# A change to a kernel

A Trainium2 kernel in Tile. Each change is traced through the code before it is run; then its result is given, and at the end why.

## The inputs

From the reference program:

~~~python
D_MODEL = 1024
BATCH = 1
SEQ = 512
DEPTH = 2
CTX_LEN = 256
GRID_W = 64
N_EVEN = (DEPTH + 1) // 2
N_ODD = DEPTH // 2
EPS = 1e-6
RET_HEADS = 4
RET_HEAD_DIM = D_MODEL // 8
RET_W = RET_HEADS * RET_HEAD_DIM
RET_CHUNK = 128
ROPE_BASE = 10000.0
ROPE_PAIRS = (RET_HEAD_DIM // 8, 3 * RET_HEAD_DIM // 16, 3 * RET_HEAD_DIM // 16)
CONV_CH = D_MODEL // 2
CONV_K = 31
EVEN_IN = 4 * RET_W + 2 * CONV_CH
EVEN_MIX = RET_W + CONV_CH
POOL_CH = D_MODEL // 2
POOL_WINDOWS = (2, 4, 8, 16)
POOL_GROUPS = len(POOL_WINDOWS)
POOL_GC = POOL_CH // POOL_GROUPS
SG_CH = D_MODEL // 2
SG_GROUPS = 4
SG_GC = SG_CH // SG_GROUPS
SG_CHUNK = 128
ODD_IN = POOL_CH + 2 * SG_CH
ODD_MIX = POOL_CH + SG_CH
D_FF = ((8 * D_MODEL // 3 + 255) // 256) * 256
kernel_name = 'hybrid_retention_conformer_pool_gmlp_prefix_dit'
_first_inputs = setup_inputs
_narrow_inputs = setup_inputs
~~~

The reference program's inputs, by name, type and shape:

~~~text
x: float32 [1, 512, 1024]
c: float32 [1, 1024]
ctx: float32 [1, 256, 1024]
c_ctx: float32 [1024]
ada_w: float32 [2, 1024, 6144]
ada_b: float32 [2, 6144]
norm_w: float32 [2, 2, 1024]
even_w_in: float32 [1, 1024, 3072]
even_w_out: float32 [1, 1024, 1024]
ret_decay_logit: float32 [1, 2, 4]
conv_dw_w: float32 [1, 31, 512]
conv_ln_w: float32 [1, 512]
conv_ln_b: float32 [1, 512]
odd_w_in: float32 [1, 1024, 1536]
odd_w_out: float32 [1, 1024, 1024]
pool_w: float32 [1, 4, 128, 128]
pool_scale: float32 [1, 512]
sg_ln_w: float32 [1, 512]
sg_ln_b: float32 [1, 512]
sg_w: float32 [1, 4, 128, 128]
sg_b: float32 [1, 4, 128]
ffn_w_gate: float32 [2, 1024, 2816]
ffn_w_up: float32 [2, 1024, 2816]
ffn_w_down: float32 [2, 2816, 1024]
final_norm_w: float32 [1024]
~~~

## The kernel

This version passes the check below. Parts that the changes do not touch are left out, as marked.

~~~python
from contextlib import ExitStack
import numpy as np
import concourse.bass as bass
import concourse.tile as tile
from concourse import mybir
from concourse._compat import with_exitstack
F32 = mybir.dt.float32
F32R = mybir.dt.float32r
BF16 = mybir.dt.bfloat16
AF = mybir.ActivationFunctionType
ALU = mybir.AluOpType
P = 128
D = 1024
KD = 8
T = 512
C = 256
NH = 4
CONV_K = 31
DFF = 2816
EPS = 1e-6
WINDOWS = (2, 4, 8, 16)
GRID_W = 64
# ... lines 23 to 29 stand in the diff
Q_AT = (5, 6, 6, 7)
Q_REST = (0.1, 0.1, 0.2, 0.2)
G_AT = (12.0, 17.0, 22.0, 27.0)
CTX_AT = (30.0, 34.0) + tuple(43.0 + 1.8 * i for i in range(8))
CSS_AT = 26.0
LW_AT = 42.0
DX_AT = (80.0, 84.0, 88.0, 92.0)
# ... lines 37 to 40 left out
AR_BUFS = 3
ADA_AHEAD = 6
PUT_DMA = range(4, 8)
WAYS = ((19, None), (20, "slots"), (21, "slots"), (22, "f"), (23, None))
R0_AT = 4.0
PREP_D = ((0, 1), (0, 4), (1, 4))
N0 = 5
# ... lines 48 to 54 stand in the diff
PREPARED = 3
AT_ONCE = 4
LATE = 2
SIDE = 5
SIDE_FIRST = 1
SIDE_EACH = 2
# ... lines 61 to 70 stand in the diff
V_FIN = 128
V_CLW = 136
V_CLB = 140
V_PSC = 144
V_CW = 148
V_N = 272
K_ID = 0
K_EDGE = 128
K_LW = 154
# ... lines 80 to 86 left out
        lo = np.clip(t - left, 0, T - 1)
        hi = np.clip(t + right, 0, T - 1)
# ... lines 89 to 91 left out
def shape_constants():
# ... lines 93 to 106 left out
    def angles(ps, pr, pc):
        parts = []
        for q, n in zip((ps, pr, pc), PAIRS):
            freq = np.float32(10000.0) ** (-np.arange(n, dtype=np.float32) / np.float32(n))
            parts.append(q[:, None].astype(np.float32) * freq[None, :].astype(np.float32))
        return np.concatenate(parts, -1).astype(np.float32)
# ... lines 113 to 124 left out
class Plan:
    INTO = {"PE": 0.29, "DVE": 0.13, "ACT": 0.13, "POOL": 0.2, "DMA": 1.4}
    def __init__(self):
        self.on = False
        self.inside = False
        self.agenda = []
        self.filler = []
        self.lead = 0.3
        self.table = None
        self.before = {}
    def begin(self):
        self.on = True
# ... lines 137 to 141 left out
        self.begun = set()
        self.pending = set()
        self.table = None
    def keys(self, ap):
        o = ap.offset % 1024
        return [(ap.name, b) for b in range(o // 128, (o + max(1, ap.free_size()) - 1) // 128 + 1)]
    def ready(self, *aps):
        return max((self.written.get(k, 0.0) for a in aps for k in self.keys(a)), default=0.0)
    def start(self, eng, ins, out=None):
        r = self.ready(*ins)
        if out is not None:
            r = max(r, self.read.get(self.before.get(out.name), 0.0))
        return max(self.free[eng], r + self.INTO[eng] if r else 0.0)
    def run(self, eng, us, ins, out):
        if not self.on:
            return
        at = self.start(eng, ins, out)
# ... lines 159 to 163 left out
        end = at + us
        self.free[eng] = end
        for k in self.keys(out):
            self.written[k] = end
        self.begun.add(out.name)
# ... lines 169 to 172 left out
        self.agenda.sort(key=lambda e: e[0])
# ... lines 174 to 209 left out
def trunk_kernel(ctx: ExitStack, tc: tile.TileContext, A, out: bass.AP):
    nc = tc.nc
    const = ctx.enter_context(tc.tile_pool(name="const", bufs=1))
    xres = ctx.enter_context(tc.tile_pool(name="xres", bufs=1))
    wraw = ctx.enter_context(tc.tile_pool(name="wraw", bufs=4))
    whl = ctx.enter_context(tc.tile_pool(name="whl", bufs=5))
# ... lines 216 to 218 left out
    banks = {"g": list(range(8))}
    held = [None] * 8
    cnt = [0]
    def nm(s):
        cnt[0] += 1
        return f"{s}{cnt[0]}"
    def slot(dt=F32, cols=T):
        return act.tile([P, cols], dt, name=nm("a"), tag="act")
# ... lines 227 to 230 left out
        plan.before[t.name], held[b] = held[b], t.name
        return t
    def by_use(bs):
        return sorted(bs, key=lambda b: plan.read.get(held[b], 1e9 if held[b] in plan.begun else 0.0))
# ... lines 235 to 241 left out
    gate = []
    def noted(op, fixed=0.06):
        def f(**kw):
            latest[0] = op(**kw).ins
            us = fixed + kw["in0"].free_size() / 945
            dve[0] += us
            plan.run("DVE", us, [v for n, v in kw.items() if hasattr(v, "free_size") and n != "out"], kw["out"])
        return f
    def pooled(op):
        def f(**kw):
            op(**kw)
            us = 0.35 if "in0" in kw and "in1" not in kw else 0.3 + 0.165 * kw["out"].free_size()
            plan.run("POOL", us, [v for n, v in kw.items() if hasattr(v, "free_size") and n != "out"], kw["out"])
        return f
    def ACT(**kw):
        last_act[0] = nc.scalar.activation(**kw).ins
        table = kw["func"] if kw["func"] in (AF.Exp, AF.Silu, AF.Gelu, AF.Sigmoid) else None
        more = [kw[n] for n in ("scale", "bias") if hasattr(kw.get(n), "free_size")]
        us = 0.1 + kw["in_"].free_size() / 1200 + 0.09 * len(more) + (1.3 if table and table != plan.table else 0.0)
        if plan.on:
            plan.table = table or plan.table
        plan.run("ACT", us, [kw["in_"]] + more, kw["out"])
# ... lines 264 to 270 left out
        nc.tensor.matmul(ps, L, R, start=start, stop=stop)
        plan.run("PE", us, (L, R), ps)
    def add_dma(out, in_):
        nc.gpsimd.dma_start(out=out, in_=in_, accum_op=ALU.add)
        if plan.on:
            plan.free["POOL"] = plan.start("POOL", (out, in_)) + 1.04
        plan.run("DMA", 0.1 + 4.2 * in_.free_size() / 1024, (out, in_), out)
    TT = noted(nc.vector.tensor_tensor)
# ... lines 279 to 282 left out
    vec = const.tile([P, V_N], F32, name="vec")
# ... lines 284 to 302 left out
    cbx = const.tile([P, D], F32, name="cbx")
    filler = []
    pace = {"rate": 0.0, "due": 0.0, "place": False, "lead": LEAD}
    def place(piece):
        at = latest[0]
# ... lines 308 to 314 left out
    def tick(us):
# ... lines 316 to 324 left out
        elif filler:
            pace["due"] += us * pace["rate"]
            while filler and pace["due"] >= filler[0][0]:
                cost, piece = filler.pop(0)
# ... lines 329 to 334 left out
        agenda.sort(key=lambda e: e[0])
# ... lines 336 to 338 left out
    def drain(keep=0):
        while len(filler) > keep:
            place(filler.pop(0)[1])
    def low_part(lo, src, hi, name):
        def steps():
            by_dma = name in DL
# ... lines 345 to 358 left out
    def split_w(raw, cols, name, pool=None):
        hi = (pool or whl).tile([P, 1024], F32R, name=nm("wh"), tag="wh")
        lo = (pool or whl).tile([P, 1024], F32R, name=nm("wl"), tag="wl")
# ... lines 362 to 364 left out
    def load_w(w, k0, kn, c0, cn, name=None):
        per = 1024 // cn
        res = []
        with tc.high_priority(offset=AHEAD):
            for a in range(0, kn, per):
                n = min(kn - a, per)
                raw = wraw.tile([P, 1024], F32, name=nm("raw"), tag="raw")
                r0 = (k0 + a) * P
                nc.sync.dma_start(out=raw[:, :n * cn].rearrange("p (k c) -> p k c", c=cn),
                                  in_=w[r0:r0 + n * P, c0:c0 + cn].rearrange("(k p) c -> p k c", p=P))
                with ExitStack() as behind:
                    for ins in gate:
                        behind.enter_context(tc.issue_after(ins))
                    hi, lo = split_w(raw[:, :n * cn], n * cn, name)
                for k in range(n):
                    s = slice(k * cn, (k + 1) * cn)
                    res.append((hi[:, s], lo[:, s]))
        return res
    extra = [None]
    def feeder(order):
        raw = []
        W = {o[3]: [] for o in order}
        todo = list(order)
        def fetch():
            if len(raw) < len(order):
                w, r0, c0 = order[len(raw)][:3]
                r = wraw.tile([P, 1024], F32, name=nm("raw"), tag="raw")
# ... lines 392 to 409 left out
        MM(ps, L, R, start=first, stop=last)
        tick(4 * R.shape[1] / 2400)
    def split(src, cols=T, name=None):
        hi = slot(F32R)
        lo = slot(F32R)
        ACT(out=hi[:, :cols], in_=src, func=AF.Copy)
        low_part(lo[:, :cols], src, hi[:, :cols], name)
        return hi[:, :cols], lo[:, :cols]
    def mm3(ps, L, R, first, last):
        (lh, ll), (rh, rl) = L, R
        MM(ps, lh, rl, start=first, stop=False)
        MM(ps, lh, rh, start=False, stop=False)
        MM(ps, ll, rh, start=False, stop=last)
# ... lines 423 to 425 left out
    def paired(tiles, operands, after=lambda k: None):
# ... lines 427 to 434 left out
    def gemm(w, kn, c0, ntile, rhs, evac, k0=0, name=None):
        cn = ntile * P
        per = 1024 // cn
        ps = [bank() for _ in range(ntile)]
        for ka in range(0, kn, per):
            kb = min(kn, ka + per)
            W = load_w(w, k0 + ka, kb - ka, c0, cn, name)
            for i in range(ntile):
                for k in range(ka, kb):
                    hi, lo = W[k - ka]
                    s = slice(i * P, (i + 1) * P)
                    mm3(ps[i], (hi[:, s], lo[:, s]), rhs[k], k == 0, k == kn - 1)
        for i in range(ntile):
            evac(i, ps[i])
    def gemm_acc(w, k0, kn, rhs, gate, name=None):
        for half in range(2):
            def ev(i, ps):
                d = half * 4 + i
                STT(out=xT[d], in0=ps, scalar=gate[:, d:d + 1], in1=xT[d], op0=ALU.mult, op1=ALU.add)
            gemm(w, kn, half * 512, 4, rhs, ev, k0, name)
    def rstd_diag(ss, mean_scale):
        n = ss.shape[1]
        nt = n // P
# ... lines 458 to 481 left out
        TT(out=sums[1], in0=sums[0], in1=sums[1], op=ALU.add)
        return sums[1]
    def norm_half(c, sums, scales, h, ready):
# ... lines 485 to 488 left out
        nt = n // P
# ... lines 490 to 493 left out
        TS(out=v, in0=p4[:, :nt], scalar1=1.0 / D, scalar2=EPS, op0=ALU.mult, op1=ALU.add)
# ... lines 495 to 497 left out
        a, s = scales()
# ... lines 499 to 505 left out
        def sub():
            k, kw = late.pop(0)
            STT(**kw)
            ready.append(k)
        for k in range(KD):
# ... lines 511 to 516 left out
            late.append((k, dict(out=lo, in0=t, scalar=s[:, k:k + 1], in1=hi.bitcast(F32),
                                 op0=ALU.add, op1=ALU.subtract)))
# ... lines 519 to 524 left out
        gate[:] = latest[0], last_act[0]
    def residuals(last, finish, prep=(), at_once=AT_ONCE, end=False):
# ... lines 527 to 529 left out
        def residual(d, i, ps, put, sums):
# ... lines 531 to 533 left out
            if end and (i, d) == (1, KD - 1):
# ... lines 535 to 543 left out
            if switch[0]:
                ACT(out=first, in_=q[:, :4], func=switch.pop())
                switch.append(None)
            if end and (i, d) == (1, KD - 2):
# ... lines 548 to 552 left out
            if sums:
                TT(out=q, in0=sums.pop(), in1=q, op=ALU.add)
# ... lines 555 to 558 left out
        for i, c in enumerate(HALVES):
            sums = []
            d = 0
            while d < KD:
                m = at_once if i == d == 0 else 1
                for j, (ps, put) in enumerate(last(range(d, d + m), c)):
                    plan.spawn(residual(d + j, i, ps, put, sums))
                    for _ in range(prep.count((i, d + j))):
# ... lines 567 to 570 left out
    def bridge(last, scales, head, prepare, prep, at_once=AT_ONCE):
        h = [(slot(F32R), slot(F32R)) for _ in range(KD)]
        ready = [[], []]
        prepare_next[0] = prepare
        residuals(last, lambda i, sums: norm_half(HALVES[i], sums, scales, h, ready[i]), prep, at_once)
        for i, c in enumerate(HALVES):
            for k in head(c, h):
                plan.until(lambda: k in ready[i])
        return h
    def put_of(d, ps, c, gate):
        return lambda: STT(out=xT[d][:, c], in0=ps, scalar=gate[:, d:d + 1], in1=xT[d][:, c],
                           op0=ALU.mult, op1=ALU.add)
    def last_of(W, rhs, gate):
        def last(ds, c):
            ps = [bank()[:, :256] for _ in ds]
            for k in range(4):
                for d, p in zip(ds, ps):
# ... lines 588 to 595 stand in the diff
            fetch()
        for _ in range(PREPARED):
            prepare()
        with tc.manual_schedule(engines=by_hand):
            banks.update(g=list(range(7)), m=[7])
            plan.begin()
            switch[0] = func
            h = bridge(last_of(W, rhs, gate), scales, lambda c, h: head(V, c, h), prepare, prep)
            end()
            plan.on = False
        banks.update(g=list(range(BANKS_G)), m=list(range(BANKS_G, 8)))
        return h
    def gate_half(W, sg):
        def head(c, h):
            ps = [bank() for _ in range(4)]
            late = LATE if c.start else 0
            for k in range(KD):
                yield k
                for i in range(4):
                    for j in range(k + 1) if i == 3 and k == late else (k,) if i < 3 or k > late else ():
                        mm3(ps[i][:, :256], cols_of(W[j], i), (h[j][0][:, c], h[j][1][:, c]), j == 0, j == KD - 1)
            for i in range(4):
                ACT(out=sg[i][:, c], in_=ps[i][:, :256], func=AF.Silu)
        return head
    def scale_vec(scale, l, i):
        a = const.tile([P, KD], F32, name=nm("av"))
        o = V_NORM + (2 * l + i) * 8
        STT(out=a, in0=scale, scalar=1.0, in1=vec[:, o:o + 8], op0=ALU.add, op1=ALU.mult)
        return a
    mods = {}
    araw = [None]
    def row_dot(raw, row, dst, last=True):
        STT(out=raw if last else dump, in0=raw, scalar=1.0, in1=row, op0=ALU.mult, op1=ALU.mult, accum_out=dst)
    def ada(l, m):
        acc = const.tile([P, KD], F32, name=nm("acc"))
        md = const.tile([P, KD], F32, name=nm("mod"))
        mods[(l, m)] = md
        def piece(d):
            def f():
                raw = araw[0].tile([P, D], F32, name=nm("ar"), tag="ar", bufs=AR_BUFS)
                r0 = m * D + d * P
                nc.sync.dma_start(out=raw, in_=A["ada_wT"][l, r0:r0 + P, :])
                row_dot(raw, cbx, acc[:, d:d + 1])
                if d == KD - 1:
                    o = V_ADAB + 48 * l + 8 * m
# ... lines 641 to 646 stand in the diff
        todo = [(m, d) for m in which for d in range(KD)]
        for m in which:
            mods[(0, m)] = const.tile([P, KD], F32, name=nm("mod"))
        def load():
            if len(raws) == len(todo):
                return
            m, d = todo[len(raws)]
            w = A["ada_wT"][0, m * D + d * P:m * D + (d + 1) * P, :]
            if len(raws) < n_ar:
                raw = araw[0].tile([P, D], F32, name=nm("ar"), tag="ar", bufs=AR_BUFS)
                nc.sync.dma_start(out=raw, in_=w)
                raws[(m, d)] = raw[:, :T], raw[:, T:]
            else:
                raws[(m, d)] = slot(), slot()
                for i, raw in enumerate(raws[(m, d)]):
                    nc.sync.dma_start(out=raw, in_=w[:, i * T:(i + 1) * T])
        def piece(m, d, i):
            def f():
                row_dot(raws[(m, d)][i], cbx[:, i * T:(i + 1) * T], accs[m][:, d, i:i + 1])
                if i:
                    load()
                if i and d == KD - 1:
                    acc = accs[m]
                    TT(out=mods[(0, m)], in0=acc[:, :, 0], in1=acc[:, :, 1], op=ALU.add)
                    o = V_ADAB + 8 * m
                    TT(out=mods[(0, m)], in0=mods[(0, m)], in1=vec[:, o:o + 8], op=ALU.add)
            return f
        return load, [(0.65, piece(m, d, i)) for m, d in todo for i in range(2)]
    def even_start(pool):
        w_in = A["even_w_in"]
        def load_ada(k):
            raws = []
            for m in range(2):
                if k < HOLD:
                    raw = pool.tile([P, D], F32, name=nm("ar"), tag="ar", bufs=START_BUFS)
                else:
                    raw = whl.tile([P, D], F32, name=nm("ar"), tag=("wh", "wl")[m])
                r0 = m * D + k * P
                nc.sync.dma_start(out=raw, in_=A["ada_wT"][0, r0:r0 + P, :])
                raws.append(raw)
            return raws
        crow = []
        for i in range(2):
            cr = pool.tile([P, D], F32, name=nm("ar"), tag="ar", bufs=START_BUFS)
            nc.gpsimd.dma_start(out=cr[0:1, :], in_=A["c2"][i:i + 1, :])
# ... lines 692 to 694 left out
        def load_wr(k):
            wr = wraw.tile([P, D], F32, name=nm("raw"), tag="raw")
            nc.sync.dma_start(out=wr, in_=w_in[k * P:(k + 1) * P, 2048:3072])
            wrs.append(wr)
        cacc = const.tile([P, 2, KD], F32, name="cacc")
        acol = const.tile([P, KD], F32, name="acol")
        xacc = const.tile([P, 2, KD], F32, name="xacc")
        adab = vec[:, V_ADAB:V_ADAB + 16].rearrange("p (m d) -> p m d", m=2)
        cbc = pool.tile([P, D], F32, name="cbc")
        hx = []
        def warm(n, rhs):
            ps = bank()
            for _ in range(n):
                MM(ps[:, :256], ones, rhs[:, :256], start=True, stop=True)
        def c_rows(i, cb):
            for j in range(2):
                s = slice(j * T, (j + 1) * T)
                ps = bank()
                MM(ps, ones[0:1, :], crow[i][0:1, s], start=True, stop=True)
                yield lambda s=s, ps=ps: ACT(out=cb[:, s], in_=ps, func=AF.Silu)
        def dots(k, m):
            row_dot(raws[k][m], cbx, xacc[:, m, k:k + 1], last=False)
        def cols(k):
            TT(out=xacc[:, :, k:k + 1], in0=xacc[:, :, k:k + 1], in1=adab[:, :, k:k + 1], op=ALU.add)
            STT(out=acol[:, k:k + 1], in0=xacc[:, 1, k:k + 1], scalar=1.0, in1=vec[:, V_NORM + k:V_NORM + k + 1],
                op0=ALU.add, op1=ALU.mult)
        def hi_of(src):
            hi = slot(F32R)
            ACT(out=hi, in_=src, func=AF.Copy)
            return hi
        def lo_of(src, hi):
            lo = slot(F32R)
            TT(out=lo, in0=src, in1=hi.bitcast(F32), op=ALU.subtract)
            return lo
        def ctx_dot(k, m):
            row_dot(raws[k][m], cbc, cacc[:, m, k:k + 1])
        Wq = []
        q_raw = []
        def q_load():
            wr = wraw.tile([P, 1024], F32, name=nm("raw"), tag="raw")
# ... lines 735 to 738 left out
        def q_split():
            n = len(Wq)
            Wq.append(split(q_raw[n // 2][:, n % 2 * T:(n % 2 + 1) * T], name='q'))
        raws.append(load_ada(0))
        nc.sync.dma_start(out=vec, in_=A["vec"])
# ... lines 744 to 747 left out
        TT(out=z1, in0=z1, in1=lgz, op=ALU.min)
# ... lines 749 to 751 left out
        for k in range(KD):
# ... lines 753 to 778 left out
            if k == 4:
                rows = list(c_rows(0, cbx))
        for f in rows:
            f()
        TT(out=sums[1], in0=sums[0], in1=sums[1], op=ALU.add)
# ... lines 784 to 791 left out
        rows = list(c_rows(1, cbc))
# ... lines 793 to 806 left out
        ps = [bank() for _ in range(8)]
        ps = ps[4:] + ps[:4]
        for k in range(KD):
# ... lines 810 to 813 left out
            else:
                W = [(wh[0], lo_of(wrs[k][:, :T], wh[0]))]
# ... lines 816 to 824 left out
            if k:
                W = [(wh[0], lo_of(wrs[k][:, :T], wh[0]))]
# ... lines 827 to 857 left out
        for _ in range(N0):
# ... lines 859 to 869 left out
    def even_mix(dpool, hx, us, ctx_cols, cacc, lg, nlg, Wq):
        araw[0] = dpool
# ... lines 872 to 876 left out
        order = [(w_in, 2 * b * P, c0, name, name) for c0, name in ((1536, "g"), (512, "k"), (1024, "v")) for b in range(4)]
# ... lines 878 to 882 left out
        W, fetch, prepare = feeder(order)
        for _ in range(2):
# ... lines 885 to 896 left out
        def tap(i, n):
            def f():
                j = order_j[n]
                wcol = cwc[:, i * CONV_K + j:i * CONV_K + j + 1]
                o, src = span(j)
                if n == 0:
                    cv[i] = slot()
                    ACT(out=cv[i], in_=us[i], func=AF.Copy, scale=wcol)
                else:
                    STT(out=cv[i][:, o], in0=us[i][:, src], scalar=wcol, in1=cv[i][:, o], op0=ALU.mult, op1=ALU.add)
# ... lines 907 to 930 left out
        for n, piece in enumerate(late):
            taps.insert(LATE_STEP * n, piece)
        for n, piece in enumerate(ada(0, 2)):
# ... lines 934 to 964 left out
        for i, ps in paired(range(NH), lambda i, k: (cols_of(Wq[k], i), hx[k])):
            Q.append(rope(ps, T, rope_x[0], rope_x[1]))
        sg = []
# ... lines 968 to 971 left out
        ps = [bank() for _ in range(4)]
# ... lines 973 to 982 left out
        def state_decay():
            for lt in range(2):
                for d in range(2):
                    k0 = K_LW + 2 * lt + d
# ... lines 987 to 992 left out
        for i, ps in paired(range(NH), lambda i, k: (cols_of(W["k"][k], i), hx[k])):
            kx.append(rope(ps, T, rope_x[0], rope_x[1]))
        kc = []
        for j, ps in paired(range(2), lambda j, k: (cols_of(hc[k], j), W["k"][k]), lambda k: k < KD - 1 and after(k)):
# ... lines 997 to 1008 left out
        for j, ps in paired(range(2), lambda j, k: (cols_of(hc[k], j), W["v"][k])):
# ... lines 1010 to 1057 left out
        for j, ps in paired(range(4), lambda j, k: (cols_of(hx[k], j), W["v"][k]), freed):
# ... lines 1059 to 1161 left out
        def side_taps(n):
            for _ in range(min(n, len(side))):
                j = side.pop(0)
                o, src = span(j)
# ... lines 1166 to 1172 left out
        plan.filler = filler
        plan.begin()
        filler.append((0.0, lambda: plan.spawn(conv_norm())))
        load, dots = ada_ahead((3, 4), 3)
        for _ in range(ADA_AHEAD):
# ... lines 1178 to 1212 left out
        banks.update(g=by_use(range(5)), m=by_use([5, 6, 7])[::-1])
        ps = [bank() for _ in range(4)]
# ... lines 1215 to 1237 left out
        banks.update(g=by_use(range(7)), m=[7])
        a = []
        def scales():
            if not a:
                drain()
                a.append(scale_vec(mods[(0, 4)], 0, 1))
            return a[0], mods[(0, 3)]
        sg4 = [slot() for _ in range(4)]
        h = bridge(last, scales, gate_half(W["f"], sg4), prepare, PREP_D, 1)
        plan.on = False
        return h, sg4
    def v_half(V, c, h):
        tiles = range(c.start // P, c.stop // P)
        ps = [bank() for _ in tiles]
        v_banks.extend(ps)
        for k in range(KD):
            yield k
            for j, p in zip(tiles, ps):
                s = slice(j * P, (j + 1) * P)
# ... lines 1257 to 1259 left out
    def v_end():
        for ps in v_banks:
            v = slot()
            ACT(out=v, in_=ps, func=AF.Gelu)
            vn.append(v)
    def odd_layer(dpool, hx):
        w_in = A["odd_w_in"]
        bcr = [dpool.tile([P, T], F32, name=f"bc{i}") for i in range(3)]
        for i in range(3):
            nc.scalar.dma_start(out=bcr[i], in_=A["rows"][i:i + 1, :].partition_broadcast(P))
        sgw = dpool.tile([P, T], F32, name="sgw")
        nc.scalar.dma_start(out=sgw, in_=A["sg_wT"])
        plw = dpool.tile([P, T], F32, name="plw")
        nc.scalar.dma_start(out=plw.rearrange("p (g d) -> p g d", g=4),
                            in_=A["pool_w"].rearrange("g c d -> c g d"))
        for v in vn:
# ... lines 1276 to 1283 left out
            TS(out=v, in0=v, scalar1=mv[:, 0:1], scalar2=r[:, 0:1], op0=ALU.subtract, op1=ALU.mult)
# ... lines 1285 to 1287 left out
        pw = split(plw)
        pooled = []
        def ev_p(i, ps):
# ... lines 1291 to 1294 left out
            t = dpool.tile([P, n], F32, name=nm("pp"), tag="pp", bufs=2)
            nc.vector.memset(t[:, 0:PAD], 0.0)
            nc.vector.memset(t[:, PAD + T:], 0.0)
            ACT(out=t[:, PAD:PAD + T], in_=ps, func=AF.Copy)
            cur, span, ln = t, 1, n
            while span < w:
                nx = dpool.tile([P, n], F32, name=nm("pq"), tag="pq", bufs=2)
# ... lines 1302 to 1306 left out
            STT(out=m, in0=cur[:, o:o + T], scalar=1.0 / w, in1=t[:, PAD:PAD + T], op0=ALU.mult, op1=ALU.subtract)
            ko = K_EDGE + sum(x - 1 for x in WINDOWS[:i])
            for a0, n0, kk in ((0, left, ko), (T - right, right, ko + left)):
                if n0:
                    TT(out=m[:, a0:a0 + n0], in0=cur[:, o + a0:o + a0 + n0], in1=kst[:, kk:kk + n0], op=ALU.mult)
                    TT(out=m[:, a0:a0 + n0], in0=m[:, a0:a0 + n0], in1=t[:, PAD + a0:PAD + a0 + n0],
                       op=ALU.subtract)
            pooled.append(split(m))
        gemm(w_in, KD, 0, 4, hx, ev_p, name='op')
        u = []
        def ev_u(i, ps):
            t = slot()
            ACT(out=t, in_=ps, func=AF.Gelu)
            u.append(t)
        gemm(w_in, KD, 512, 4, hx, ev_u, name='ou')
        pool_cat = []
        for g in range(4):
            s = slice(g * P, (g + 1) * P)
# ... lines 1325 to 1327 left out
            ACT(out=t, in_=ps, func=AF.Copy, scale=vec[:, V_PSC + g:V_PSC + g + 1])
            pool_cat.append(split(t))
        sg_cat = []
        for g in range(4):
            ps = bank()
            for n in range(4):
                nc.tensor.matmul(ps[:, n * P:(n + 1) * P], vn[n][:, g * P:(g + 1) * P],
                                 sgw[:, g * P:(g + 1) * P], start=True, stop=True)
            t = slot()
            TT(out=t.rearrange("p (n q) -> p n q", n=4), in0=ps.rearrange("p (n q) -> p n q", n=4),
               in1=bcr[2][:, g * P:(g + 1) * P].unsqueeze(1).broadcast_to([P, 4, P]), op=ALU.add)
# ... lines 1339 to 1380 stand in the diff
            self.last.append(None)
            return len(self.loads) - 1
        def fetch(self):
            while len(self.raws) < len(self.loads):
                n = len(self.raws)
                if n >= self.RAWS and self.last[n - self.RAWS] >= len(self.made):
                    return
                key, w, r0, rows, c0, cn = self.loads[n]
                own = n % self.RAWS >= 4
                raw = (self.pool if own else wraw).tile([P, 1024], F32, name=nm("raw"), tag="rawx" if own else "raw",
                                                        **({"bufs": self.RAWS - 4} if own else {}))
# ... lines 1392 to 1398 stand in the diff
                self.last[u] = n
            self.preps.append((key, sums))
            return n
        def sums(self, n):
            while self.summed < min(n, len(self.preps)):
                f = self.preps[self.summed][1]
                self.summed += 1
                if f:
                    f()
        def ahead(self, n):
            while len(self.made) < min(n, len(self.preps)):
                self.sums(len(self.made) + 1)
# ... lines 1411 to 1426 stand in the diff
        n1, n2 = HALVES
        n = n1.stop
        B = {"11": [tuple(x[:, n1] for x in h[k]) for k in range(4)],
             "21": [tuple(x[:, n1] for x in h[4 + k]) for k in range(4)],
             "22": [tuple(x[:, n2] for x in h[4 + k]) for k in range(4)]}
        F = {}
        def quarter(name, j, c):
            def f():
                t = F[name] = pool.tile([P, 4 * n], F32, name=nm("gp"), tag="gp")
                for k in range(4):
                    hi, lo = h[4 * j + k]
                    TT(out=t[:, k * n:(k + 1) * n], in0=hi[:, c].bitcast(F32), in1=lo[:, c].bitcast(F32), op=ALU.add)
# ... lines 1439 to 1445 stand in the diff
            def g():
                B[name] = []
                for c in (slice(0, T), slice(T, 2 * T)):
                    hi, lo = split(F[f][:, c])
                    B[name] += [(hi[:, :n], lo[:, :n]), (hi[:, n:], lo[:, n:])]
            return g
# ... lines 1452 to 1454 left out
    class Gate:
        def __init__(self, pool, nt, later):
            self.np, self.later = nt // 2, later
            self.t = [pool.tile([P, 1024], F32, name=nm("gp"), tag="gp") for _ in range(2)]
# ... lines 1459 to 1462 left out
        def put(self, i, j, ps, sb=None):
            o = self.at(i, j)
            if sb is None:
                ACT(out=o, in_=self.view(ps), func=AF.Silu)
            else:
                TT(out=o, in0=self.view(ps), in1=self.view(sb), op=ALU.add)
                self.later.append(lambda: ACT(out=o, in_=o, func=AF.Silu))
    class Up:
        def __init__(self, gate):
            self.g = gate
        def put(self, i, j, ps, sb=None):
            o = self.g.at(i, j)
            if sb is not None:
                t = slot()[:, :sb.free_size()]
# ... lines 1477 to 1483 stand in the diff
        g5 = mods[(l, 5)]
# ... lines 1485 to 1490 stand in the diff
            per, cn = 8 // nt, nt * P
            for ka in range(0, kn, per):
                key = (w.name, w.offset, r0 + ka, c0)
                i = line.load(key, w, r0 + ka, per, c0, cn)
                m = line.prep(key, [i])
                def f(ka=ka, m=m):
                    if not ps:
                        ps.extend(bank() for _ in range(nt))
                    hi, lo = line.made[m]
                    for i in range(nt):
                        for k in range(ka, ka + per):
                            s = slice((k - ka) * cn + i * P, (k - ka) * cn + (i + 1) * P)
                            mm3(ps[i], (hi[:, s], lo[:, s]), rhs()[k], k == 0, k == kn - 1)
                steps.append((f, (lambda: [done(i, p) for i, p in enumerate(ps)]) if ka + per == kn else None))
        def down(f0, nt, G):
            for half in range(2):
                def put(i, ps, half=half):
                    d = half * 4 + i
                    STT(out=xT[d], in0=ps, scalar=g5[:, d:d + 1], in1=xT[d], op0=ALU.mult, op1=ALU.add)
                straight(wd, f0, nt, half * T, lambda: G, put)
        def seven(w, c0, nt, B, make):
            hw = nt // 2 * P
            cols = slice(0, nt // 2 * n)
            key = lambda x: (w.name, w.offset, c0, x)
            q = line.q
            load = {}
            for x, r0, cc in (("11", 0, c0), ("21", 0, c0 + hw), ("22", 4, c0 + hw), ("12", 4, c0)):
                load[x] = line.load(key(x), w, r0, 4, cc, hw)
            def s2():
                q[key("s1")] = combine(q[key("21")], q[key("22")], ALU.add)
                q[key("s2")] = combine(q[key("s1")], q[key("11")], ALU.subtract)
            def s3():
                q[key("s3")] = combine(q[key("11")], q[key("21")], ALU.subtract, q[key("21")])
            def s4():
                q[key("s4")] = combine(q[key("12")], q[key("s2")], ALU.subtract, q[key("12")])
            acc, tmp = {}, {}
            def product(to, a, b, fresh, after, uses=(), sums=None):
                m = line.prep(key(a), [load[x] for x in uses], sums)
                def f():
                    hi, lo = line.made[m]
                    if fresh:
                        acc[to] = bank()
                    for p in range(nt // 2):
                        for k in range(4):
                            s = slice(k * hw + p * P, k * hw + (p + 1) * P)
                            o = acc[to][:, p * n:(p + 1) * n]
                            rh, rl = B[b][k]
                            for j, (x, y) in enumerate(((hi, rl), (hi, rh), (lo, rh))):
                                nc.tensor.matmul(o, x[:, s], y, start=fresh and p == k == j == 0, stop=False,
                                                 skip_group_check=True)
                steps.append((f, lambda: after(acc[to][:, cols])))
            def first(ps):
                tmp["out"] = make()
                tmp["u"] = slot()[:, cols]
                ACT(out=tmp["u"], in_=ps, func=AF.Copy)
# ... lines 1546 to 1557 left out
        def rows_of(gate, G):
            def half(t):
                def f():
                    if gate().np == 1:
                        hi, lo = slot(F32R), slot(F32R)
                    else:
                        hi, lo = (pool.tile([P, 1024], F32R, name=nm("gp"), tag="gp") for _ in range(2))
                    for m in range(gate().np):
                        s = slice(m * T, (m + 1) * T)
                        ACT(out=hi[:, s], in_=gate().t[t][:, s], func=AF.Copy)
                        TT(out=lo[:, s], in0=gate().t[t][:, s], in1=hi[:, s].bitcast(F32), op=ALU.subtract)
                        G.append((hi[:, s], lo[:, s]))
# ... lines 1570 to 1572 left out
        def up(c0, sg, nt):
            G = []
            def ev_up(i, ps):
                t = sg[i]
                TT(out=t, in0=ps, in1=t, op=ALU.mult)
                G.append((slot(F32R), slot(F32R)))
                ACT(out=G[i][0], in_=t, func=AF.Copy)
                for j in range(max(0, i - 1), i + 1 if i == nt - 1 else i):
                    TT(out=G[j][1], in0=sg[j], in1=G[j][0].bitcast(F32), op=ALU.subtract)
            straight(wu, 0, KD, c0, lambda: h, ev_up, nt)
            return G
        def ev_gate(i, ps):
# ... lines 1585 to 1590 stand in the diff
        down(0, 4, G)
        f0, done = 6, (4, 2, up(4 * P, sg1, 2))
        for nt in SEVENS:
            gt = []
            def new(gt=gt, nt=nt):
                gt.append(Gate(pool, nt, later))
                return gt[0]
            seven(wg, f0 * P, nt, B, new)
            if done and f0 + nt < DFF // P:
                down(*done)
                done = None
            seven(wu, f0 * P, nt, B, lambda gt=gt: Up(gt[0]))
            G = []
            steps.append((None, lambda gt=gt, G=G: filler.extend(rows_of(lambda: gt[0], G))))
            if done:
                down(*done)
            done = f0, nt, G
            f0 += nt
        W = []
        for c0 in (0, T):
            for k in range(0, 4, 2):
                key = ("last", c0, k)
                W.append(line.prep(key, [line.load(key, wd, done[0] + k, 2, c0, T)]))
        with tc.manual_schedule(engines=by_hand):
            with tc.high_priority(offset=AHEAD), ExitStack() as behind:
                for ins in gate_of_h:
# ... lines 1617 to 1622 stand in the diff
                    after()
                    continue
                f()
                m += 1
                line.sums(m + DEPTH)
                todo, later[:] = later[:], []
                if after:
                    after()
                line.ahead(m + DEPTH)
                for g in todo:
                    g()
# ... lines 1634 to 1639 stand in the diff
        Wt = [line.made[i] for i in W]
        cut = [[(hi[:, s], lo[:, s]) for hi, lo in Wt[2 * c:2 * c + 2] for s in (slice(0, T), slice(T, 2 * T))] for c in range(2)]
        return end(cut, done[2], g5)
    by_hand |= {mybir.EngineType.DVE, mybir.EngineType.Activation, mybir.EngineType.PE}
    with ExitStack() as even:
        with tc.manual_schedule(engines=by_hand):
            with tc.tile_pool(name="start", bufs=1) as pool:
                begun = even_start(pool)
# ... lines 1648 to 1666 stand in the diff
        n = HALVES[0].stop
        def finish(i, sums):
            c = HALVES[i]
            p4 = [bank("m"), bank()]
            for m, q in enumerate(sums):
                yield [q]
# ... lines 1673 to 1676 left out
            for j in range(2):
                TS(out=v[:, j:j + 1], in0=p4[j][:, :1], scalar1=1.0 / D, scalar2=EPS, op0=ALU.mult, op1=ALU.add)
# ... lines 1679 to 1687 left out
            for k in range(0, KD, 2):
                o = slot()
                for d in range(2):
                    STT(out=o[:, n * d:n * (d + 1)], in0=xT[k + d][:, c],
                        scalar=vec[:, V_FIN + k + d:V_FIN + k + d + 1], in1=pb, op0=ALU.mult, op1=ALU.mult)
# ... lines 1693 to 1696 left out
                over.append(True)
        over = []
        with tc.manual_schedule(engines=by_hand):
            plan.begin()
            residuals(last_of(W, rhs, gate), finish, end=True)
            plan.until(lambda: over)
# ... lines 1703 to 1709 stand in the diff
    f = {n: np.asarray(a) for n, a in inputs.items()}
    cont = np.ascontiguousarray
    def cols(v):
        return v.reshape(-1, P).T
    vec = np.concatenate([
        cols(f["ada_b"]), cols(f["norm_w"]), cols(f["final_norm_w"]), cols(f["conv_ln_w"][0]),
# ... lines 1716 to 1719 left out
    arrays = {
        "xT": cont(f["x"][0].T),
        "ctxT": cont(f["ctx"][0].T),
        "vec": cont(vec),
        "kst": kst, "lin": lin, "rope": rope,
        "ret_decay_logit": cont(f["ret_decay_logit"][0].reshape(1, 8)),
        "rows": cont(np.stack([f["sg_ln_w"][0], f["sg_ln_b"][0], f["sg_b"][0].reshape(512)])),
# ... lines 1727 to 1729 left out
        "ada_wT": cont(f["ada_w"].transpose(0, 2, 1)),
        "even_w_in": cont(f["even_w_in"][0]),
        "even_w_out": cont(f["even_w_out"][0]),
        "odd_w_in": cont(f["odd_w_in"][0]),
        "odd_w_out": cont(f["odd_w_out"][0]),
        "ffn_w_gate": cont(f["ffn_w_gate"]),
        "ffn_w_up": cont(f["ffn_w_up"]),
        "ffn_w_down": cont(f["ffn_w_down"]),
    }
    nc = bacc.Bacc("TRN2", target_bir_lowering=False, num_devices=1)
    A = {n: nc.dram_tensor(f"in_{n}", a.shape, F32, kind="ExternalInput").ap() for n, a in arrays.items()}
    out = nc.dram_tensor("outT", (D, T), F32, kind="ExternalOutput").ap()
    with tile.TileContext(nc) as tc:
        trunk_kernel(tc, A, out)
    r = run_bass_kernel_spmd(nc, [{f"in_{n}": a for n, a in arrays.items()}], core_ids=[0])
    return cont(r.results[0]["outT"].T)[None]
~~~

## The check

Each version is built for the chip and then run in the instruction-level simulator with its race detector on. The run must end, and the outputs must be finite and agree with the reference within bounds. A version can fail by a data race, a semaphore race, a deadlock, NaN or inf, wrong values, a read of memory that it has not written, or a refusal by the build. The simulator fills memory that was never written with NaN and refuses most reads of bytes that still belong to an earlier tile. Tile gives a tile its slot at its first write; tiles of one tag take their slots in the order in which the code first writes them, while other ready work may be reordered; a deadlock over slots is found when the kernel is built.

## Change 1, to the kernel above

~~~diff
--- before.py
+++ after.py
@@ -23,7 +23,7 @@
 HALVES = (slice(0, 256), slice(256, 512))
 PAIRS = (16, 24, 24)
 AHEAD = 100
-ADA_RATE = 0.25
+ADA_RATE = 0.12
 START_BUFS = 6
 DL = ('q', 'k', 'v', 'r', 'c', 'f')
 LEAD = 2.0
@@ -48,7 +48,7 @@
 PREP = 0.6
 ADA_AT = 3
 BANKS_G = 6
-WAY_V = ("extra", "extra", None, None)
+WAY_V = ("slots", "slots", None, None)
 WAY_F = ("extra", None, "slots", None)
 PREP_V = ((1, 6),)
 PREP_F = ((1, 6),)
@@ -61,10 +61,12 @@
 SIDE_STEP = 3.5
 LATE_STEP = 2
 COLD = 3.0
-PIECES = (8, 6, 4, 4)
 SEVENS = (4, 4, 4, 4)
 GP_BUFS = 6
 DEPTH = 5
+ADA_1 = (2, 1)
+ADA_2 = (2, 1)
+BY_DMA = 8
 FILLS = (0, 1, 1, 0, 1, 1, 1, 1, 2, 2, 2)
 V_ADAB = 0
 V_NORM = 96
@@ -588,8 +590,7 @@
                     mm3(p, cols_of(W[d // 4][k], d % 4), (rhs[k][0][:, c], rhs[k][1][:, c]), k == 0, k == 3)
             return [(p, put_of(d, p, c, gate)) for d, p in zip(ds, ps)]
         return last
-    def cross(w, k0, rhs, gate, name, order, scales, head, prep, func, end=lambda: None):
-        W = [load_w(w, k0, 4, c0, 512, name) for c0 in (0, 512)]
+    def cross(W, rhs, gate, order, scales, head, prep, func, end=lambda: None):
         drain()
         V, fetch, prepare = feeder(order)
         for _ in order:
@@ -641,6 +642,26 @@
                     TT(out=md, in0=acc, in1=vec[:, o:o + 8], op=ALU.add)
             return f
         return [(1.2, piece(d)) for d in range(KD)]
+    def ada_row(pool, which):
+        raw = pool.tile([P, D], F32, name=nm("ar"), tag="ar")
+        todo = [(l, m, d) for l, m in which for d in range(KD)]
+        accs = {}
+        for l, m in which:
+            accs[(l, m)] = const.tile([P, KD], F32, name=nm("acc"))
+            mods[(l, m)] = const.tile([P, KD], F32, name=nm("mod"))
+        def load(n):
+            if n < len(todo):
+                l, m, d = todo[n]
+                nc.sync.dma_start(out=raw, in_=A["ada_wT"][l, m * D + d * P:m * D + (d + 1) * P, :])
+        def piece(n, l, m, d):
+            def f():
+                row_dot(raw, cbx, accs[(l, m)][:, d:d + 1])
+                load(n + 1)
+                if d == KD - 1:
+                    o = V_ADAB + 48 * l + 8 * m
+                    TT(out=mods[(l, m)], in0=accs[(l, m)], in1=vec[:, o:o + 8], op=ALU.add)
+            return f
+        return lambda: load(0), [(1.2, piece(n, *t)) for n, t in enumerate(todo)]
     def ada_ahead(which, n_ar):
         accs = {m: const.tile([P, KD, 2], F32, name=nm("acc")) for m in which}
         raws = {}
@@ -1339,42 +1360,21 @@
             TT(out=t, in0=t, in1=u[g], op=ALU.mult)
             sg_cat.append(split(t))
         gemm_acc(A["odd_w_out"], 0, 4, pool_cat, mods[(1, 2)], 'oa')
+        drain()
         a = scale_vec(mods[(1, 4)], 1, 1)
         sg = [slot() for _ in range(4)]
         order = [(A["ffn_w_gate"][1], 2 * b * P, 0, "f", WAY_F[b]) for b in range(4)]
-        h = cross(A["odd_w_out"], 4, sg_cat, mods[(1, 2)], 'ol', order, lambda: (a, mods[(1, 3)]),
+        W = [load_w(A["odd_w_out"], 4, 4, c0, 512, 'ol') for c0 in (0, 512)]
+        h = cross(W, sg_cat, mods[(1, 2)], order, lambda: (a, mods[(1, 3)]),
                   lambda V, c, h: gate_half(V["f"], sg)(c, h), PREP_F, AF.Silu)
         return h, sg
-    def ffn(l, begun, end):
-        wg, wu, wd = A["ffn_w_gate"][l], A["ffn_w_up"][l], A["ffn_w_down"][l]
-        h, sg0 = begun
-        g5 = mods[(l, 5)]
-        f0 = 0
-        for nf in PIECES:
-            G = []
-            for fa in range(0, nf, 4):
-                nt = min(4, nf - fa)
-                c0 = (f0 + fa) * P
-                sg = sg0 if c0 == 0 else [slot() for _ in range(nt)]
-                def ev_gate(i, ps, c=slice(0, T)):
-                    ACT(out=sg[i][:, c], in_=ps, func=AF.Silu)
-                def ev_up(i, ps):
-                    TT(out=sg[i], in0=ps, in1=sg[i], op=ALU.mult)
-                    G.append(split(sg[i]))
-                if c0:
-                    gemm(wg, KD, c0, nt, h, ev_gate, name=f'g{l}')
-                gemm(wu, KD, c0, nt, h, ev_up, name=f'u{l}' if c0 else f'v{l}')
-            if f0 + nf < DFF // P:
-                gemm_acc(wd, f0, nf, G, g5, f'd{l}')
-            else:
-                return end(wd, f0, G, g5, f'l{l}')
-            f0 += nf
     class Line:
-        RAWS = 6
+        RAWS = 5
         def __init__(self, pool):
             self.pool = pool
             self.loads, self.last, self.raws = [], [], []
             self.preps, self.made, self.summed = [], [], 0
+            self.by_dma = set()
             self.q = {}
         def load(self, key, w, r0, rows, c0, cn):
             self.loads.append((key, w, r0, rows, c0, cn))
@@ -1392,7 +1392,7 @@
                 nc.sync.dma_start(out=raw[:, :rows * cn].rearrange("p (k c) -> p k c", c=cn),
                                   in_=w[r0 * P:(r0 + rows) * P, c0:c0 + cn].rearrange("(k p) c -> p k c", p=P))
                 self.raws.append(raw)
-                self.q[key] = [raw[:, x:x + T] for x in range(0, rows * cn, T)]
+                self.q[key] = [raw[:, :rows * cn]]
         def prep(self, key, uses, sums=None):
             n = len(self.preps)
             for u in uses:
@@ -1411,16 +1411,25 @@
                 src = self.q[self.preps[len(self.made)][0]]
                 hi = whl.tile([P, 1024], F32R, name=nm("wh"), tag="wh")
                 lo = whl.tile([P, 1024], F32R, name=nm("wl"), tag="wl")
-                for i, x in enumerate(src):
-                    ACT(out=hi[:, i * T:(i + 1) * T], in_=x, func=AF.Copy)
-                for i, x in enumerate(src):
-                    c = slice(i * T, (i + 1) * T)
-                    TT(out=lo[:, c], in0=x, in1=hi[:, c].bitcast(F32), op=ALU.subtract)
+                n = src[0].free_size()
+                parts = [(x, slice(i * n, (i + 1) * n)) for i, x in enumerate(src)]
+                for x, c in parts:
+                    ACT(out=hi[:, c], in_=x, func=AF.Copy)
+                for x, c in parts:
+                    if len(self.made) in self.by_dma:
+                        ACT(out=lo[:, c], in_=hi[:, c].bitcast(F32), func=AF.Copy, scale=-1.0)
+                        add_dma(lo[:, c].bitcast(F32), x)
+                    else:
+                        TT(out=lo[:, c], in0=x, in1=hi[:, c].bitcast(F32), op=ALU.subtract)
                 self.made.append((hi, lo))
                 self.fetch()
     def combine(a, b, op, out=None):
-        out = out or [slot() for _ in a]
-        for o, x, y in zip(out, a, b):
+        out = out or [slot() for _ in range(2)]
+        k = max(len(out), len(a), len(b))
+        def cut(t):
+            n = t[0].free_size() // (k // len(t))
+            return [x[:, i:i + n] for x in t for i in range(0, x.free_size(), n)]
+        for o, x, y in zip(cut(out), cut(a), cut(b)):
             TT(out=o, in0=x, in1=y, op=op)
         return out
     def blocks(h, pool):
@@ -1439,7 +1448,7 @@
             return f
         def sub(out, a, b):
             def f():
-                o, x, y = ([t[:, :T], t[:, T:]] for t in (F[out], F[a], F[b]))
+                o, x, y = ([F[t]] for t in (out, a, b))
                 combine(x, y, ALU.subtract, o)
             return f
         def both(name, f):
@@ -1477,7 +1486,7 @@
                 TT(out=t, in0=ps, in1=sb, op=ALU.add)
                 ps = t
             TT(out=o, in0=self.g.view(ps), in1=o, op=ALU.mult)
-    def ffn_seven(l, begun, end, pool):
+    def ffn(l, begun, end, pool, spare, every, by_dma):
         gate_of_h = list(gate)
         wg, wu, wd = A["ffn_w_gate"][l], A["ffn_w_up"][l], A["ffn_w_down"][l]
         h, sg0 = begun
@@ -1485,6 +1494,7 @@
         line = Line(pool)
         steps = []
         later, filler = [], []
+        start_spare, spare = spare
         n = HALVES[0].stop
         def straight(w, r0, kn, c0, rhs, done, nt=4):
             ps = []
@@ -1585,6 +1595,7 @@
             sg1.append(slot())
             ACT(out=sg1[i], in_=ps, func=AF.Silu)
         sg1 = []
+        line.by_dma.update(range(by_dma))
         filler.extend(made_of_h)
         G = up(0, sg0, 4)
         straight(wg, 0, KD, 4 * P, lambda: h, ev_gate, 2)
@@ -1617,6 +1628,7 @@
                     behind.enter_context(tc.issue_after(ins))
                 line.fetch()
                 line.ahead(DEPTH)
+            start_spare()
             m = 0
             for f, after in steps:
                 if f is None:
@@ -1634,6 +1646,8 @@
                 for _ in range(FILLS[m] if m < len(FILLS) else 1):
                     if filler:
                         filler.pop(0)()
+                if spare and m % every[0] < every[1]:
+                    spare.pop(0)[1]()
             for g in later + filler:
                 g()
         banks.update(g=list(range(BANKS_G)), m=list(range(BANKS_G, 8)))
@@ -1648,19 +1662,17 @@
             banks.update(g=[0, 1, 2, 3], m=[4, 5, 6, 7])
             begun = even_mix(even.enter_context(tc.tile_pool(name="even", bufs=1)), *begun)
     banks.update(g=list(range(BANKS_G)), m=list(range(BANKS_G, 8)))
-    with tc.tile_pool(name="ada", bufs=1) as pool, tc.tile_pool(name="more", bufs=2) as extra[0]:
-        araw[0] = pool
-        filler.extend(ada(0, 5))
-        for m in range(6):
-            filler.extend(ada(1, m))
-        pace["rate"] = ADA_RATE
-        pace["place"] = True
-        def to_odd(w, k0, rhs, gate, name):
-            drain()
-            a = scale_vec(mods[(1, 1)], 1, 0)
-            order = [(A["odd_w_in"], 2 * b * P, 1024, "v", WAY_V[b]) for b in range(4)]
-            return cross(w, k0, rhs, gate, name, order, lambda: (a, mods[(1, 0)]), v_half, PREP_V, AF.Gelu, v_end)
-        hx = ffn(0, begun, to_odd)
+    def to_odd(W, rhs, gate):
+        a = scale_vec(mods[(1, 1)], 1, 0)
+        order = [(A["odd_w_in"], 2 * b * P, 1024, "v", WAY_V[b]) for b in range(4)]
+        return cross(W, rhs, gate, order, lambda: (a, mods[(1, 0)]), v_half, PREP_V, AF.Gelu, v_end)
+    ar = ctx.enter_context(tc.tile_pool(name="ada", bufs=1))
+    banks.update(g=list(range(8)), m=list(range(BANKS_G, 8)))
+    with tc.tile_pool(name="gp", bufs=GP_BUFS) as pool:
+        hx = ffn(0, begun, to_odd, pool, ada_row(ar, [(0, 5)] + [(1, m) for m in range(4)]), ADA_1, BY_DMA)
+    start, filler[:] = ada_row(ar, [(1, 4)])
+    pace.update(rate=ADA_RATE, due=0.0, place=True)
+    start()
     with tc.tile_pool(name="odd", bufs=1) as pool, tc.tile_pool(name="one", bufs=1) as extra[0]:
         begun = odd_layer(pool, hx)
     def tail(W, rhs, gate):
@@ -1703,7 +1715,7 @@
             plan.on = False
     banks.update(g=list(range(8)), m=list(range(BANKS_G, 8)))
     with tc.tile_pool(name="gp", bufs=GP_BUFS) as pool:
-        ffn_seven(1, begun, tail, pool)
+        ffn(1, begun, tail, pool, ada_row(ar, [(1, 5)]), ADA_2, 0)
 def kernel(**inputs):
     import concourse.bacc as bacc
     from concourse.bass_utils import run_bass_kernel_spmd
~~~

### Trace

1. The diff in order.
 - Constants: `ADA_RATE` goes from 0.25 to 0.12, `WAY_V` to "slots", `PIECES` goes away; `ADA_1 = ADA_2 = (2, 1)` and `BY_DMA = 8` are new.
 - `cross`: takes a ready `W` instead of loading it.
 - `ada_row`: one `raw` tile [128, 1024] F32 of tag "ar", refilled by `nc.sync.dma_start`; new `acc` and `mod` tiles in `const`.
 - `odd_layer`: `drain()` stands before `scale_vec(mods[(1, 4)], ...)`, and `W` is loaded by `load_w`.
 - The old `ffn` is removed; with it goes its delivery of `mods` through the global filler.
 - `Line`: `RAWS` 5, `by_dma` set, `q[key]` is one whole view; `ahead` can build `lo` by ACT plus an accumulating DMA.
 - `combine`: cuts lists to a common width; `sub` passes one 1024-wide view each.
 - `ffn_seven` becomes `ffn` for both layers, with `spare, every, by_dma`; `start_spare()` before the loop, one `spare` piece on some steps.
 - Main body: pool "ada" opened from `ctx`, banks g = 0..7 for layer 0, two `ada_row` batches for layer 0 and (1, 4), one for (1, 5).

2. `ada_row` buffer. `load(0)` writes `raw`; piece 0 reads it in `row_dot` (which also overwrites `raw`, as `last=True`), then `load(1)` writes it again. The DMA write follows the DVE instruction on the same tile, so Tile orders it by WAR/WAW. For 40 pieces the last trip calls `load(40)`, where `n < len(todo)` is false. Every load has one dot after it. Closed.

3. `by_dma`. `hi` is written by ACT; `lo` = -1.0 * `hi` by ACT; then `add_dma(lo[:, c].bitcast(F32), x)` adds F32 to F32. The Trainium skill's DMA page ties accumulation to the GpSimd queue, and `add_dma` uses `nc.gpsimd.dma_start`. The result is x - hi, as TT gives. Does a concurrent access meet the same bytes? The ACT write, the DMA and the later matmul are all accesses of tile `lo`, which Tile orders with semaphores. Closed.

4. `combine` widths. For layer loads `rows * cn` is 4 * 256 = 1024, so `q[key]` is one view of 1024. With `out` None: two slots of 512, `k = max(2, 1, 1) = 2`; `cut(a)` has n = 1024 // 2 = 512, two pieces; `cut(out)` n = 512 // 1, two pieces. For `s1 - q11`, a has two parts and b one: again 512. For `s3`, all lists have one view, k = 1, n = 1024. For `sub`, likewise 1024. In `ahead`, `src` of one view gives n = 1024 and one part; two slots give n = 512 and two parts. All columns are covered once.

5. Who writes `mods[(0, 5)]`? Before the change the filler got `ada(0, 5)`. Now the only printed writer is `ada_row(ar, [(0, 5)] + ...)`. The tile is created there, but its bytes are written only at
 `if d == KD - 1: ... TT(out=mods[(l, m)], in0=accs[(l, m)], in1=vec[...])`,
 that is in piece n = 7 of the list. Pieces 0 to 6 write columns of `acc` but not the `mod` tile.

6. When does piece 7 run? In the step loop `m` starts at 0 and rises after `f()`. The line is `if spare and m % every[0] < every[1]: spare.pop(0)[1]()`, with (2, 1): a pop only for even m. Pops come at m = 2 (piece 0), 4 (1), 6 (2), 8 (3), 10 (4), 12 (5), 14 (6), 16 (7). So `mods[(0, 5)]` is first written in the trace at m = 16. `start_spare()` only issues `load(0)`, it computes nothing.

7. When is `g5 = mods[(l, 5)]` first read? The steps in order of appending:
 - `up(0, sg0, 4)` calls `straight(wu, 0, KD, c0, ...)` with nt = 4, so `per = 8 // 4 = 2` and ka = 0, 2, 4, 6: steps m = 1 to 4.
 - `straight(wg, 0, KD, 4 * P, ..., ev_gate, 2)`: per = 4, ka = 0, 4: m = 5, 6.
 - `down(0, 4, G)`: half 0 is `straight(wd, 0, 4, 0, lambda: G, put)`, per = 2, ka = 0, 2: m = 7, 8. Half 1: m = 9, 10.
 At m = 8, `ka + per == kn`, so `after` calls `done(i, p)`, which is
 `STT(out=xT[d], in0=ps, scalar=g5[:, d:d + 1], in1=xT[d], op0=ALU.mult, op1=ALU.add)`.
 Four such instructions read columns 0 to 3 of `g5` at m = 8, and four read columns 4 to 7 at m = 10.

8. Could something put the write ahead of these reads? The loop calls `if after: after()` directly, before `line.ahead`, the fills and the spare pop, so at m = 8 only pieces 0, 1, 2 have been issued. `put` is not appended to `later`. The fills pop the local `filler`, which holds `made_of_h` and later `rows_of`, none of them ada pieces. `even_mix` prints `ada(0, 2)` and `ada_ahead((3, 4), 3)`; even if an unseen line there wrote a (0, 5) tile, `ada_row` rebinds `mods[(0, 5)]` to a new tile before `ffn` evaluates `g5`. The argument is evaluated before the body, so `g5` is exactly the new tile. The engine DVE is in `by_hand` under `manual_schedule`, so its program order is the code's. A dependency tracker sees the STT as a reader with no earlier writer, and the later TT as a write after it; it cannot turn the two round. The suspicion stands.

9. The other vectors. (1, 0) to (1, 3) end at piece 39, at m = 80. The steps total 10, then `up(4 * P, sg1, 2)` 2, `down(4, 2)` 2, four `seven` pairs of 7 + 7 = 56, and three downs of 4 = 12: 82 steps. Forty even values up to 80 exist, so `mods[(1, 1)]` is ready for `to_odd`. (1, 4) is drained before `scale_vec` in `odd_layer`.

10. Layer 1 has the same pattern: `ada_row(ar, [(1, 5)])` with `ADA_2 = (2, 1)` completes at m = 16, and `down(0, 4, G)` reads at m = 8 and 10. The same read-before-write occurs a second time.

11. Space: `ar` takes 4 KiB per partition from layer 0's ffn to the end, while `RAWS` drops the private raw tiles from 2 to 1, saving 4 KiB in the ffn. The "more" pool is gone. Growth is small. Layer 0 uses eight banks in g, and `cross` resets them to 7 and 1 before its m bank is needed.

12. Weighing: the read of `g5` before any write is in the fixed DVE order, so it holds on every schedule. The bytes of the fresh `const` tile have no writer when the first `down` scales its PSUM result. The access itself is the first failure, and NaN in `xT` would only be its consequence. The forecast is a read of memory never written, at the first `down` of layer 0.

Verdict before the run: it reads memory that it has not written, or goes out of bounds (chance of passing: 4 in 100).

### Result

The version deadlocked.

~~~text
DeadlockException: Deadlock detected!
Tile ar1088_6462 (needed by I-6465, InstDMACopy from kernel.py::655) is waiting for a slot of tag 'ar' of pool 'ada' (bufs=1); all of that tag's slots are held by ar554_2908.
Tile raw626_3058 (needed by I-3059, InstDMACopy from kernel.py::1392) is waiting for a slot of tag 'rawx' of pool 'gp' (bufs=1); all of that tag's slots are held by raw599_2997.
Tile wh603_3005 (needed by I-3007, InstActivation from kernel.py::259) is waiting for a slot of tag 'wh' of pool 'whl' (bufs=5); all of that tag's slots are held by wh588_2973, wh591_2980, wh594_2987, wh597_2993, wh600_2999.
Tile raw605_3009 (needed by I-3010, InstDMACopy from kernel.py::1392) is waiting for a slot of tag 'raw' of pool 'wraw' (bufs=4); all of that tag's slots are held by raw590_2978, raw593_2985, raw596_2991, raw602_3003.
If the tiles on a line above must be live at the same time, raise bufs= for their tag or give some of them another tag.
  line 1754, in kernel: with tile.TileContext(nc) as tc:
~~~

## Trying a fix

The message shows `wh603` waiting while five `wh` tiles hold the tag. `ahead(self, n)` tests `n` in its `while`, and the added `n = src[0].free_size()` rebinds it to 1024, or 512 after `s1` or `s2`. The initial `line.ahead(DEPTH)` therefore prepares every operand before a step. The numbers 2973 to 3010 leave no room for matmuls. `wh588` is preparation 6, read at step 7, whose `G` needs activations of step 4; these stand behind `wh603`'s I-3007 in the fixed ACT order. The raw and `ar` waits follow. The width needs its own name. Deciding steps 5 to 8 and 10 give another fault, `g5` read at m = 8 before its write at m = 16; eight pieces must precede the loop in both layers.

~~~diff
--- before.py
+++ after.py
@@ -1412,6 +1412,6 @@
                 hi = whl.tile([P, 1024], F32R, name=nm("wh"), tag="wh")
                 lo = whl.tile([P, 1024], F32R, name=nm("wl"), tag="wl")
-                n = src[0].free_size()
-                parts = [(x, slice(i * n, (i + 1) * n)) for i, x in enumerate(src)]
+                wide = src[0].free_size()
+                parts = [(x, slice(i * wide, (i + 1) * wide)) for i, x in enumerate(src)]
                 for x, c in parts:
                     ACT(out=hi[:, c], in_=x, func=AF.Copy)
@@ -1630,4 +1630,6 @@
                 line.ahead(DEPTH)
             start_spare()
+            for _ in range(KD):
+                spare.pop(0)[1]()
             m = 0
             for f, after in steps:
~~~

With the bound intact, five operands are prepared first and one more per step, so each wait for a `wh` slot stands behind the matmuls that free it. The eight early pieces write `g5` before any `down`. Layer 0 keeps 32 pieces, popped by m = 64; layer 1 keeps none, which `if spare` allows. No tile is added. The risk is another fault behind the deadlock, in slots of `act`, in the five raws or at the handover to `cross`. Chance of passing: 77 in 100.

The patched version passed the check.

The pass confirms that the patched build no longer deadlocks; it was not run on a chip. The rename cures the fault. The second hunk was not tested alone, so its need rests on the code. "Must precede the loop" is too strong: the pieces have to precede only the `after` at m = 8. Placing all eight before the loop gives up their interleaving with the first steps on DVE. `ADA_1` still spaces the other 32.

## Why change 1 failed

A `while` in Python reads its bound anew on each trip, so an assignment to the parameter in the body moves it. The replaced lines of `ahead` used the constant `T` and left `n` alone.

The second fault's rule is that, in the hand-kept DVE order, the writer of a vector has to stand before its first reader. Before the change, `mods[(l, 5)]` was not written inside the step loop.

On a chip. The build stops while the instructions are being ordered, so no program exists and nothing reaches a chip.

The trace in hindsight. Step 4 is true of the widths but stopped too early. It evaluated "`src` of one view gives n = 1024 and one part" and checked only the widths, as if `n` were a fresh local. Running the loop of `ahead` for a second trip would have shown a bound of min(1024, number of preps), against the five slots of `whl`.

No step tested how much one call of `line.ahead` makes. What step 8 says of the order within the loop is true.

Steps 5 to 8 and 10 found a second fault by the code, but no run showed it, since the build reports the slot cycle first. Step 12 therefore had no ground to name it as the first failure. In the patched version eight pieces are issued before the loop in each layer, so the writer of `mods[(l, 5)]` precedes the reads at m = 8 and 10.

To carry over. When a change adds an assignment inside a loop, check that its name is not one that the loop's condition or a later line still reads with its old value. Then run the loop's second trip against the slot count of the tags it fills.
